# A change to a kernel

A Trainium2 kernel in raw Bass. Each change is traced through the code before it is run; then its result is given, and at the end why.

## The inputs

From the reference program:

~~~python
D_MODEL = 1024
BATCH = 1
SEQ = 512
DEPTH = 1
HEAD_DIM = 64
BRANCH_W = D_MODEL // 4
N_BRANCH = 4
N_HEADS = BRANCH_W // HEAD_DIM
SC_K = 3
SB_BLOCK = 128
SSM_GROUPS = 2
SSM_STATE = 64
SSM_CONV_K = 4
SSM_CHUNK = 256
SSM_CONV_DIM = BRANCH_W + 2 * SSM_GROUPS * SSM_STATE
MOBA_BLOCK = 256
MOBA_TOPK = 3
MOBA_QCHUNK = 128
SEQ_MULTIPLE = 256
FFN_HIDDEN = ((8 * D_MODEL + 3 * 256 - 1) // (3 * 256)) * 256
RMS_EPS = 1e-6
W_A_IN = 3 * BRANCH_W
W_B_IN = 3 * BRANCH_W
W_C_IN = BRANCH_W + SSM_CONV_DIM + N_HEADS
W_D_IN = 3 * BRANCH_W
W_G_IN = N_BRANCH * D_MODEL
IN_SPLITS = [W_A_IN, W_A_IN + W_B_IN, W_A_IN + W_B_IN + W_C_IN,
             W_A_IN + W_B_IN + W_C_IN + W_D_IN]
N_IN = W_A_IN + W_B_IN + W_C_IN + W_D_IN + W_G_IN
CHUNK = 64
EPS = 1e-6
ATT_HEADS = 16
ATT_KV_HEADS = 2
ATT_GROUP = ATT_HEADS // ATT_KV_HEADS
ATT_WIDTH = ATT_HEADS * HEAD_DIM
KV_WIDTH = ATT_KV_HEADS * HEAD_DIM
WINDOW = 128
WINDOW_CHUNKS = WINDOW // CHUNK
ROPE_THETA = 500000.0
def setup_inputs(seed=0):
    out = dict(first_inputs(seed))
    for name, value in second_inputs(seed + 1).items():
        if name != "x":
            out[name + "_2"] = value
    return out
def setup_inputs(seed=0):
    import zlib
    import numpy as np
    out = dict(_drawn_inputs(seed))
    spreads = {}
    factors = {'ssm_conv_b': 4.486,
     'ssm_norm_g': 6.155,
     'norm2_g': 4.616,
     'final_g': 2.75,
     'norm_g_2': 3.039,
     'b_merge_2': 24.563,
     'att_sinks_2': 64.0,
     'sg_b_2': 2.889,
     'sg_ln_g_2': 8.0,
     'sg_ln_b_2': 28.96}
    for name, (base, spread) in spreads.items():
        noise = np.random.default_rng([zlib.crc32(name.encode()), seed]).standard_normal(out[name].shape)
        drawn = base * np.exp(spread * noise) if base else spread * noise
        out[name] = __import__('jax').numpy.asarray(drawn.astype(out[name].dtype))
    for name, factor in factors.items():
        out[name] = (out[name] * factor).astype(out[name].dtype)
    return out
~~~

## The kernel

This version passes the check below. Parts that the changes do not touch are left out, as marked.

~~~python
import numpy as np
import concourse.bass as bass
from concourse import mybir
from contextlib import ExitStack
from dataclasses import dataclass
SEQ, DM = 512, 1024
P = 128
KD = DM // P
TT = SEQ // P
HEADS, DH = 4, 64
BW = HEADS * DH
FFN = 2816
# ... lines 13 to 22 left out
IN_QD = IN_DT + HEADS
# ... lines 24 to 55 left out
def build_program(nc, par_xt, cst1, cst2a, w_in, w_branch, w_o, w_gu, w_down, w_in2, sg_w, sg_b, ln_g,
# ... lines 57 to 62 left out
    with ctx:
# ... lines 64 to 67 left out
        def sem(name):
            if name not in sems:
                sems[name] = ctx.enter_context(nc.semaphore(name))
            return sems[name]
# ... lines 72 to 125 left out
        p_blocks = place("p_blocks", [P, 1280], Z0 + 90)
# ... lines 127 to 175 left out
        w_blocks = [place(f"w_blocks{i}", [P, 1024], Z0 + at) for i, at in enumerate((80, 98))]
        w_turned_p = [place(f"w_turned_p{i}", [P, 1024], Z0 + 68 + 4 * i) for i in range(2)]
# ... lines 178 to 213 left out
        wdt_in = place("wdt_in", [P, KD, HEADS], Z0 + 25)
        ident = c1[:, 0:128]
        u_incl = c1[:, 128:256]
        ones = c1[:, 256:384]
        neg_strict = c1[:, 384:512]
        negmask = c1[:, 512:640]
        warm = place("warm", [P, P], U0)[:, :]
        def pcol(name, i, n=1):
            return prm[:, PAR[name][0] + i:PAR[name][0] + i + n]
        rcol = sml[:, 4:8]
        dtv = sml[:, 8:24]
        dta = sml[:, 24:40]
        dts = sml[:, 40:56]
        dts2 = sml[:, 56:72]
        dtq = sml[:, 72:88]
        adt = sml[:, 88:104]
        adt_past = sml[:, 40:52]
        acs = sml[:, 104:120]
        ealog = sml[:, 120:124]
        fgng = sml[:, 124:132]
        mmx = sml[:, 132:136]
        mnm = sml[:, 136:140]
        mls = sml[:, 140:144]
        mrl = sml[:, 144:148]
        wnm = sml[:, 148:156]
        wls = sml[:, 156:164]
        wsum = sml[:, 72:88]
        wmx = sml[:, 8:72].rearrange("p (m h e i) -> p m h e i", m=8, h=2, e=2)
        ln_sum = sml[:, 172:176]
        ln_neg = sml[:, 176:180]
        ln_sq = sml[:, 180:184]
        lrs = sml[:, 228:232]
        row_sq = sml[:, 172:180].rearrange("p (t h) -> p t h", h=2)
        row_b = sml[:, 180:184]
        row_sq2 = sml[:, 184:186]
        half_c = sml[:, 232:252]
        G = [ctx.enter_context(nc.psum_tensor(f"gemm{i}", [P, 512], f32)) for i in range(4)]
        mix01 = ctx.enter_context(nc.psum_tensor("mix01", [P, 1024], f32))
        M = [mix01[:, 0:512], mix01[:, 512:1024]] + [ctx.enter_context(nc.psum_tensor(f"mix{i}", [P, 512], f32)) for i in (2, 3)]
        SQ0, SQ1, SQ2 = M[0:2], M[0:2], M[2:4]
        X_PIECES = (slice(0, 1), slice(1, 2), slice(2, 3), slice(3, 4), slice(4, 6), slice(6, 8))
        xt = par_xt[:, P:].rearrange("p (k s) -> p k s", k=KD)
        FIRST_IN = ("first_raw0", "first_raw1", "first_raw2", "raw_in0")
        WARM = 9
        STEPS = KD * TT
        BY_DMA = 12
        S_PE = 2 * BY_DMA
        W_AT = ((12,), (4, 20), (12,), (4, 20))
        W_END = STEPS + 5
        w_score = mix01[:, :].rearrange("p (h e c) -> p h e c", h=2, e=2)
        def w_min(v):
            return wnm[:, 4 * (v % 2):4 * (v % 2) + 4].rearrange("p (h e) -> p h e", h=2)
        def w_sums(v):
            return wsum[:, 8 * (v % 2):8 * (v % 2) + 8].rearrange("p (h e i) -> p h e i", h=2, e=2)
        def w_total(v):
            return wls[:, 4 * (v % 2):4 * (v % 2) + 4].rearrange("p (h e) -> p h e", h=2)
        def w_from(s):
            return P if s % TT == 0 else 0
        def za_tile(m):
            return za[:, m % 4, :] if m < 6 else za_last[:, m - 6, :]
        def as_f32(ap):
            return ap.bitcast(f32)
        def outer(row):
            return row.rearrange("p (c q) -> p c q", q=P)[:, 0::3, :]
        def halves(bank, row):
            return (outer(row), outer(bank[0:64, :])), (row[:, P:3 * P], bank[64:P, P:3 * P])
        def head_rows(h):
            return slice(64 * (h % 2), 64 * (h % 2) + 64)
        def array_halves(h, q, k):
            own, other = head_rows(h), head_rows(h + 1)
            return (q[own, h // 2, :], k[own, h // 2, :]), (qs[other, h // 2, :], ks[other, h // 2, :])
        def cols(w, c0, n, k0=0, k=KD):
            return w[k0 * P:(k0 + k) * P, bass.ds(c0, n)].rearrange("(k p) c -> p k c", p=P)
        def o2_block(k0, f, k=4):
            return w_o2[k0 // 4, f][:, k0 % 4:k0 % 4 + k]
        xs_rows = nc.dram_tensor("xs_rows", (SEQ, BW), f32, kind="Internal").ap()
        w_rows = nc.dram_tensor("w_rows", (2, P, 1024), f32, kind="Internal").ap()
        p_rows = nc.dram_tensor("p_rows", (2, P, 1280), f32, kind="Internal").ap()
        x2_rows = nc.dram_tensor("x2_rows", (SEQ, DM), f32, kind="Internal").ap()
        o2_sums = nc.dram_tensor("o2_sums", (4, P, 4, 512), f32, kind="Internal").ap()
        SUM_1, SUM_3, SUM_2, SUM_4 = range(4)
        N_A, N_VV = 12, 8
        ORDER = (0, 2, 3, 1)
        N_B = 16
        n_b0, n_c0 = N_A, N_A + N_B
        n_d0 = n_c0 + 4
        ffn_units = []
        _n, _h = n_d0, 0
        for part in FFN_PARTS:
            ffn_units.append((_n, part, _h))
            _n += part + 4
            _h += part
# ... lines 306 to 411 left out
        def _(sp):
# ... lines 413 to 422 left out
            def first_weights(q):
                sp.dma_start(raw[:, 0, 2 * q:2 * q + 2], cols(w_in, IN_XA, UC, 2 * q, 2)).then_inc(sem(FIRST_IN[q]), 16)
# ... lines 425 to 431 left out
                load_x(q + 2)
            for n, c in enumerate(a_cols):
                if n >= 1:
                    slot_free(n)
                    if c is None:
                        for i, cv in enumerate((IN_VD, IN_VB)):
                            load(n, cols(w_in, cv, UC, 4 * (n - N_VV), 4), raw[:, n % 2, i::2, :])
                    else:
                        load(n, cols(w_in, c, UC))
                if n == 7:
                    sp.wait_ge(sem("ya"), 2)
                    sp.wait_ge(sem("silu"), 4)
                    for half, whole in ((bmx, bm), (cmx, cm)):
                        for to in (0, 64):
                            sp.dma_start(half[to:to + 64, :], whole[64 - to:P - to, :]).then_inc(sem("bc_swapped"), 16)
                    sp.wait_ge(sem("x_turned"), 1)
                    for f in range(2):
                        for q in range(4):
                            sp.dma_start(xs_rows[:, f * P + 32 * q:f * P + 32 * q + 32].rearrange("(j a) b -> a j b", a=32),
                                         xs_turned[32 * q:32 * q + 32, f, :].rearrange("a (j b) -> a j b", b=32)).then_inc(sem("x_stored"), 16)
                    sp.wait_ge(sem("x_stored"), 128)
                    sp.dma_start(xdt[:, :, :], xs_rows.rearrange("(t p) c -> p t c", p=P)).then_inc(sem("rows_in"), 16)
                if n == 1:
                    sp.dma_start(c1[:, :], cst1).then_inc(sem("c1_in"), 16)
                    sp.dma_start(wdt_in[:, :, :], cols(w_in, IN_DT, HEADS)).then_inc(sem("wdt_in"), 16)
            def stream(n0, count, sources):
                with sp.Fori(0, count // 2) as i:
                    for j in range(2):
                        u, slot = 2 * i + j, (n0 + j) % 2
                        parts = sources(u, slot)
                        for src, _ in parts:
                            sp.lower_val(src.offset * 4)
                        sp.wait_ge(sem("lo_done"), 2 * u + 2 * (n0 - 1))
                        for src, dst in parts:
                            sp.dma_start(dst, src).then_inc(sem(f"raw_in{slot}"), 16)
            def tiles_of(w, c0, k0=0, k=KD, dst=raw, at=0):
                return lambda u, slot: (cols(w, u * UC + c0, UC, k0, k), dst[:, slot, at:at + k])
            def both(*of):
                return lambda u, slot: [f(u, slot) for f in of]
            def swap_rows(q, k):
                for half, whole in ((qs, q), (ks, k)):
                    for to in (0, 64):
                        sp.dma_start(half[to:to + 64, :, :], whole[64 - to:P - to, :, :]).then_inc(sem("swapped"), 16)
            def turned_through(i):
                sp.wait_ge(sem("p_turned"), i + 1)
                for f in range(4):
                    sp.dma_start(p_rows[i % 2].rearrange("(j a) (k c) -> a k j c", a=32, c=P)[:, :, :, 32 * f:32 * f + 32],
                                 p_blocks[32 * f:32 * f + 32, :].rearrange("a (k j b) -> a k j b", j=4, b=32)).then_inc(sem("p_stored"), 16)
                if 2 <= i < HEADS + 2:
                    sp.wait_ge(sem("mo_o"), i - 1)
                elif i >= HEADS + 2:
                    sp.wait_ge(sem("st_o"), i - HEADS - 1)
                sp.wait_ge(sem("p_stored"), 64 * (i + 1))
                sp.dma_start(p_t[i % 2][:, :], p_rows[i % 2]).then_inc(sem("p_in"), 16)
            TURNED_BEHIND = {3: 0, 4: 1, 5: 2, 6: 3, 7: 4, 9: 5, 10: 6, 12: 7}
            for q, br in enumerate(ORDER):
                for u in range(4):
                    n = n_b0 + 4 * q + u
                    slot_free(n)
                    load(n, cols(w_in, IN_G + br * DM + u * UC, UC))
                    load(n, cols(w_branch[br], u * UC, UC, 0, 2), raw_b[:, n % 2])
                    if n == n_b0 + 1:
                        sp.wait_ge(sem("yc_lo"), 2)
                        sp.wait_ge(sem("tile_free"), tiles_before(8))
                        swap_rows(qd, kd)
                    if n - n_b0 in TURNED_BEHIND:
                        turned_through(TURNED_BEHIND[n - n_b0])
                    if n == n_b0 + 5:
                        sp.wait_ge(sem("mo_s"), HEADS)
                        sp.wait_ge(sem("tile_free"), tiles_before(12))
                        swap_rows(qb, kb)
            stream(n_c0, 4, both(tiles_of(w_o, 0)))
            sp.wait_ge(sem("tile_done"), tiles_before(n_c0))
            for f, (n0, part, h0) in enumerate(ffn_units):
                half = part // 2
                stream(n0, part, lambda u, slot: [(cols(w_gu, (u + h0) * P + c, P), raw[:, slot, :, at:at + P])
                                                  for c, at in ((0, 0), (FFN, P))])
                def down_from(c0):
                    return both(tiles_of(w_down, c0, h0, half), tiles_of(w_down, c0, h0 + half, part - half, raw, half))
                if f < len(FFN_PARTS) - 1:
                    if f:
                        sp.wait_ge(sem("o_out"), 64)
                    else:
                        sp.wait_ge(sem("act_lo"), 2)
                    for i, (k0, side) in enumerate(((0, 0), (0, 1), (4, 1), (4, 0))):
                        sp.dma_start(blk_b[i][:, :, :], o2_block(k0 + 2 * f, side, 2)).then_inc(sem("wT_in"), 16)
                    stream(n0 + part, 4, down_from(0))
                    sp.wait_ge(sem("o2_sum"), 4 * f + 4)
                    for s, i in ((SUM_1, 2), (SUM_3, 1), (SUM_2, 0), (SUM_4, 3)):
                        sp.dma_start(o2_sums[s][:, 2 * f:2 * f + 2], blk_b[i][:, :, :]).then_inc(sem("o_out"), 16)
                    continue
                stream(n0 + part, 2, down_from(0))
                sp.wait_ge(sem("tile_done"), tiles_before(n0 + part))
                sp.dma_start(cs2[:, :, :], cst2a.rearrange("p (a s) -> p a s", a=2)).then_inc(sem("c2_in"), 16)
                stream(n0 + part + 2, 2, down_from(2 * UC))
            slot_free(n_e0)
            for k in (0, 4):
                load(n_e0, cols(w_in2, I2_K, UC, k, 4), raw[:, n_e0 % 2, k:k + 4])
            sp.wait_ge(sem("tile_done"), tiles_before(n_e0))
            sp.dma_start(wT[:, :, :], sg_w).then_inc(sem("wT_in"), 16)
            def stream_pairs(n0, first, second):
                with sp.Fori(0, 4) as p:
                    for j, (w, c0) in enumerate((first, second)):
                        slot = (n0 + j) % 2
                        src = cols(w, p * UC + c0, UC)
                        sp.lower_val(src.offset * 4)
                        sp.wait_ge(sem("lo_done"), 4 * p + 2 * (n0 + j - 1))
                        sp.dma_start(raw[:, slot], src).then_inc(sem(f"raw_in{slot}"), 16)
            def swap_rotary(p):
                sp.wait_ge(sem("tile_free"), tiles_before(n_qz + 2 * p) + 2)
                for r in (0, 64):
                    for a, b in ((0, 8), (8, 0)):
                        sp.dma_start(rope_t[r + a:r + a + 8, :, :], rope_s[r + b:r + b + 8, :, :]).then_inc(sem("rope_in"), 16)
            def store_turned(m):
                sp.wait_ge(sem("x_turned"), m + 2)
                if m:
                    sp.wait_ge(sem("x_stored"), 128 + 64 * m)
                for f in range(4):
                    sp.dma_start(x2_rows[:, m * P + 32 * f:m * P + 32 * f + 32].rearrange("(j a) b -> a j b", a=32),
                                 x_turned[m % 4][32 * f:32 * f + 32, :].rearrange("a (j b) -> a j b", b=32)).then_inc(sem("x_stored"), 16)
            def store_probs(v):
                sp.wait_ge(sem("w_tb"), v + 1)
# ... lines 554 to 564 stand in the diff
                load(n, cols(w_in2, (I2_ZA if j else I2_Q) + p * UC, UC))
            def load_wide(u):
                slot_free(n_vs + u)
                slot = raw[:, (n_vs + u) % 2].rearrange("p (k a) c -> p k (a c)", a=2)
                load(n_vs + u, cols(w_in2, I2_VS + u // 2 * 512, 512, 4 * (u % 2), 4), slot)
            load_qz(n_qz)
            load_qz(n_qz + 1)
            sp.wait_ge(sem("key_s"), 1)
            for a, b in ((0, 8), (8, 0)):
                for kv in range(2):
                    sp.dma_start(key_t[a:a + 8, kv, :], key_s[64 * kv + b:64 * kv + b + 8, :]).then_inc(sem("key_in"), 16)
            load_qz(n_qz + 2)
            swap_rotary(0)
            load_qz(n_qz + 3)
# ... lines 579 to 625 stand in the diff
            sp.dma_start(bsb[:, :, :].rearrange("p g i -> p (g i)"), sg_b.partition_broadcast(P)).then_inc(sem("c2_in"), 16)
            for u in range(1, 4):
                slot_free(n_ao + u)
                load(n_ao + u, cols(w_ao, u * UC, UC))
            stream(n_ga, 4, both(tiles_of(w_in2, I2_GA)))
            stream_pairs(n_uz, (w_in2, I2_U), (w_in2, I2_ZS))
            stream(n_gs, 4, both(tiles_of(w_in2, I2_GS)))
            sp.wait_ge(sem("mixed_ps"), KD)
            sp.wait_ge(sem("o_out"), 128)
            for f in range(2):
                sp.dma_start(blk_v[f][:, :, :], o2_sums[SUM_3] if f else o2_block(0, 0)).then_inc(sem("wT_in"), 16)
            stream(n_gs + 4, 2, both(tiles_of(w_so, 0)))
            sp.wait_ge(sem("tile_free"), tiles_before(n_gs + 4))
            sp.wait_ge(sem("wT_in"), 176)
            for i in range(2):
                sp.dma_start(blk_a[i][:, :, :], o2_sums[SUM_1][:, 2 * i:2 * i + 2]).then_inc(sem("wT_in"), 16)
            stream(n_gs + 6, 2, both(tiles_of(w_so, 2 * UC)))
            for i in range(2):
                slot_free(n_o2 + i)
                load(n_o2 + i, o2_block(4, 0) if i else o2_sums[SUM_4], wide(raw, (n_o2 + i) % 2))
            sp.wait_ge(sem("tile_done"), T_END)
            sp.wait_ge(sem("wT_in"), 208)
            sp.dma_start(blk_q[:, :, :], o2_sums[SUM_2]).then_inc(sem("wT_in"), 16)
            sp.dma_start(blk_w[R3][:, :, :], o2_block(4, 1)).then_inc(sem("wT_in"), 16)
            sp.wait_ge(sem("x_stored"), 128 + 64 * KD)
            for t in (2, 0, 1, 3):
                sp.dma_start(xr[t][:, :], x2_rows[t * P:(t + 1) * P, :]).then_inc(sem("rows_in"), 16)
            sp.wait_ge(sem("y2_sum"), KD)
            sp.dma_start(fg2b[:, :], fg2_row.partition_broadcast(P)).then_inc(sem("c2_in"), 16)
            for t, h, done, count in ((2, 0, "out_dve", 1), (2, 1, "out_act", 1), (3, 0, "out_dve", 2), (3, 1, "out_act", 2),
                                      (0, 0, "row_pre", 13), (0, 1, "out_dve", 3), (1, 1, "out_dve", 4)):
                sp.wait_ge(sem(done), count)
                sp.dma_start(out[t * P:(t + 1) * P, h * 512:(h + 1) * 512], xr[t][:, h * 512:(h + 1) * 512]).then_inc(sem("o_out"), 16)
            sp.wait_ge(sem("o_out"), 256)
        @block.gpsimd
        def _(pool):
            def rest(n, s, with_b=False, up=1):
                pool.wait_ge(sem("hi_done"), n + 1)
                if with_b:
                    a = lambda t: t[:, s].rearrange("p k c -> p (k c)")
                    nc.gpsimd.tensor_tensor(a(wlo_b), a(raw_b), as_f32(a(whi_b)), ALU.subtract)
                for j in range(2):
# ... lines 668 to 778 left out
        for h in range(HEADS):
# ... lines 780 to 792 left out
        def _(pe):
# ... lines 794 to 912 left out
            def st_acs():
                pe.wait_ge(sem("adt"), 1)
                mm(M[3][:, 0:TT * HEADS], u_incl, adt, start=True, stop=False)
                pe.wait_ge(sem("adt"), 2)
                mm(M[3][:, HEADS:TT * HEADS], ones, adt_past, start=False, stop=True).then_inc(sem("acs_ps"), 1)
# ... lines 918 to 930 left out
            def st_mh1(h):
# ... lines 932 to 935 left out
                for t in range(TT):
                    sums = acs[:, t * HEADS + h:t * HEADS + h + 1].broadcast_to((P, P))
# ... lines 938 to 978 left out
            def st_mo3(h):
                pe.wait_ge(sem("p_in"), 16 * (h + 1))
# ... lines 981 to 983 left out
            def st_st1(h):
                if h == 0:
                    pe.wait_ge(sem("tile_free"), tiles_before(12))
                    pe.wait_ge(sem("mo_e"), HEADS)
# ... lines 988 to 996 left out
            def st_st3(h):
                pe.wait_ge(sem("p_in"), 16 * (HEADS + h + 1))
                pe.wait_ge(sem("yb_lo" if h else "yd_lo"), h or HEADS)
# ... lines 1000 to 1014 left out
            for i in range(N_B):
# ... lines 1016 to 1018 left out
                for j in range(2):
                    T = tiles_before(n) + 2 * j
                    gemm_fm(T, n, s, hh, hl, KD, j * P, j == 0)
                    if i % 4 == 0 and j == 0:
                        pe.wait_ge(sem(("ya_lo", "yc_lo", "yd_lo", "yb_lo")[i // 4]), (2, 2, HEADS, HEADS)[i // 4])
# ... lines 1024 to 1093 left out
                    mm(M[i][:, :], ones_r[:, :], acc12h[i][:, :], start=True, stop=False)
                    last = mm(M[i][:, :], ones_r[:, :], acc12l[i][:, :], start=False, stop=True)
                last.then_inc(sem("norm_ps"), 1)
            unit_last_k(n_e0, hh, hl, KD, ("h_lo", 2 * KD))
            def turn_keys():
                pe.wait_ge(sem("R3"), 1)
                pe.wait_ge(sem("tile_free"), tiles_before(n_e0) + 2)
                for t in range(TT):
                    last = nc.tensor.transpose(M[2][:, t * P:(t + 1) * P], wpt[:, 0, t * P:(t + 1) * P], ident)
                last.then_inc(sem("r_ps"), 1)
            pos = [0]
            def keys_of(c):
                return (1,) if c == 0 else (0, 1)
            def w_scores(v):
                m = v // 2
                if v % 4 == 0:
                    pe.wait_ge(sem("q_ready"), v // 4 + 1)
                if v == 0:
                    pe.wait_ge(sem("k_ready"), 1)
                else:
                    pe.wait_ge(sem("w_read"), v)
                kv = m // 4
                for e in range(2):
                    for i in range(2):
                        n = 4 * (v % 2) + 2 * e + i
                        k0 = max(n - 2, 0)
                        lo = 64 * (k0 + 2 - n + i)
                        for h in range(2):
                            r = slice(64 * h, 64 * h + 64)
                            last = mm(w_score[64 * i:64 * i + 64, h, e, lo:192 + 64 * i], q2[r, m % 4, n * 64:n * 64 + 64],
                                      k2[r, kv, k0 * 64:n * 64 + 64], start=True, stop=True)
                last.then_inc(sem("w_ps"), 1)
            def w_turn(s):
                m, c = s // TT, s % TT
                pe.wait_ge(sem("w_p"), s + 1)
                if s > S_PE:
                    pe.wait_ge(sem("w_pt"), s - S_PE)
                for h in range(2):
                    for kb_ in keys_of(c):
                        last = nc.tensor.transpose(M[2][:, (2 * h + kb_) * P:(2 * h + kb_ + 1) * P],
                                                   wp[:, s % 3, h, kb_ * P:(kb_ + 1) * P], ident)
                last.then_inc(sem("w_t"), 1)
            def w_values(s):
                m, c = s // TT, s % TT
                if s < S_PE:
                    pe.wait_ge(sem("w_in"), 16 * (s // 2 + 1))
                    by_block = w_turned_p[s // 2 % 2].rearrange("p (f k b) -> p k f b", k=8, b=32)
                    turned = lambda k: by_block[:, s % 2 * 4 + k]
                else:
                    pe.wait_ge(sem("w_pt"), s - S_PE + 1)
                    turned = lambda k: wpt[:, s % 2, k * P:(k + 1) * P]
                if c == 0 and m >= 1:
                    pe.wait_ge(sem("w_o"), m)
                kv = m // 4
                for h in range(2):
                    for kb_ in keys_of(c):
                        last = mm(M[3][64 * h:64 * h + 64, c * P:(c + 1) * P], v2[:, c - 1 + kb_, kv * DH:(kv + 1) * DH],
                                  turned(2 * h + kb_),
                                  start=(kb_ == keys_of(c)[0]), stop=(kb_ == 1))
                last.then_inc(sem("w_v"), 1)
            def w_slot():
                i = pos[0]
                if i % 2 == 0:
                    if i < STEPS:
                        w_scores(i // 2)
                first = i - 4 if i % 2 == 0 else i - 5
                if (S_PE <= first < STEPS) if i % 2 == 0 else (0 <= first < S_PE):
                    w_values(first)
                    w_values(first + 1)
                if S_PE <= i - 2 < STEPS:
                    w_turn(i - 2)
                pos[0] += 1
            for p in range(4):
                n = n_qz + 2 * p
                for u in range(2):
                    for j in range(2):
                        gemm_fm(tiles_before(n + u) + j, n + u, (n + u) % 2, hh, hl, KD, j * P, j == 0,
                                hooks={at: w_slot for at in W_AT[2 * u + j]} if p else {4: sum_both} if u == 0 and j == 0 else None)
                        if p == 0 and u == 0 and j == 1:
                            turn_keys()
            for p in range(4):
                n = n_vs + p
                wide_unit(n, p % 2, tiles_before(n - p % 2), lambda t: w_slot())
            unit_last_k(n_ao, ath, atl, KD, ("at_lo", 0), hooks={2: w_slot})
            for p in range(1, 4):
                unit_fm(n_ao + p, ath, atl)
            def normed_2(xi, k):
                if xi < 3:
                    kt, tok = ((k, slice(0, HALF)), (k + 4, slice(0, HALF)), (k + 4, slice(HALF, SEQ)))[xi]
                    return hh[:, kt, tok], hl[:, kt, tok]
                if xi == 6:
# ... lines 1185 to 1249 left out
        def _(act):
# ... lines 1251 to 1274 left out
            act.dma_start(raw[:, 0, 0:2], cols(w_in, IN_XA, UC, 0, 2)).then_inc(sem(FIRST_IN[0]), 16)
# ... lines 1276 to 1338 left out
            def st_st1(h):
                act.preload_act_table_set(EXP_LN)
                act.wait_ge(sem("st_vec"), 3 * h + 1)
                act.wait_ge(sem("p_turned"), HEADS + h)
# ... lines 1343 to 1523 left out
                    seven_before(HIDDEN[f + 1][0])
                    sum_hi(HIDDEN[f + 1][0], S1)
                    continue
                split(n0 + part + 1)
                for m in range(KD):
                    n = n0 + part + m // 2
                    act.wait_ge(sem("tile_free"), tiles_before(n) + m % 2 + 1)
                    if m >= 2:
                        act.wait_ge(sem("acc"), KD + 2 * (m - 1))
                    fn(hh[:, m, :], xT[:, m, :], ACT.Copy, scale=fgng[:, m:m + 1]).then_inc(sem("h_hi"), 1)
                    if m % 2 and m < KD - 1:
                        split(n + 2)
                    fn(SQ1[m % 2][:, :], xT[:, m, :], ACT.Square)
                    fn(SQ2[m % 2][:, :], xT[:, m, :], ACT.Square, scale=pcol("fg", m)).then_inc(sem("sq12"), 1)
            split(n_e0 + 1)
            act.preload_act_table_set(EXP_LN)
            act.wait_ge(sem("norm_ps"), 2)
            link(fn(r1[:, :], M[0][:, :], ACT.Ln, scale=1.0 / DM, bias=pcol("eps", 0)))
            fn(r2[:, :], r1[:, :], ACT.Exp, scale=-1.0).then_inc(sem("rms12"), 1)
            act.wait_ge(sem("rms12"), 1)
            fn(r1[:, :], r1[:, :], ACT.Exp, scale=-0.5).then_inc(sem("rms12"), 1)
            act.wait_ge(sem("n3_var"), 1)
            rsqrt(r2[:, :], r2[:, :], DM).then_inc(sem("rms12"), 1)
            act.preload_act_table_set(EXP_TANH)
            split(n_qz + 1)
            act.wait_ge(sem("key_s"), 1)
            for a, b in ((0, 8), (8, 0)):
                for kv in range(2):
                    act.dma_start(key_t[64 + a:72 + a, kv, :], key_s[64 * kv + b:64 * kv + b + 8, :]).then_inc(sem("key_in"), 16)
            pos = [0]
            def w_exp(v):
                act.wait_ge(sem("w_nm"), v + 1)
                for e in range(2):
                    s = 2 * v + e
                    if s >= S_PE + 3:
                        act.wait_ge(sem("w_t"), s - 2 - S_PE)
                    elif s >= 3:
                        act.wait_ge(sem("w_tb"), (s - 3) // 2 + 1)
                    for h in range(2):
                        last = fn(wp[:, s % 3, h, w_from(s):], w_score[:, h, e, w_from(s):], ACT.Exp,
                                  bias=w_min(v)[:, h, e:e + 1], accum_out=w_sums(v)[:, h, e, 0:1])
                last.then_inc(sem("w_read"), 1)
# ... lines 1566 to 1571 stand in the diff
                    act.wait_ge(sem("w_v"), s - 1)
                if s % TT == 0:
                    for h in range(2):
                        last = fn(wpt[:, s % 2, (2 * h + 1) * P:(2 * h + 2) * P], M[2][:, (2 * h + 1) * P:(2 * h + 2) * P], ACT.Copy)
                else:
                    last = fn(wpt[:, s % 2, :], M[2][:, :], ACT.Copy)
                last.then_inc(sem("w_pt"), 1)
            def w_out(m):
                act.wait_ge(sem("w_o"), m + 1)
                fn(ath[:, m, :], att_t[:, :], ACT.Copy).then_inc(sem("at_hi"), 1)
            def w_slot():
# ... lines 1583 to 1588 stand in the diff
                    w_out((i - 7) // TT)
                pos[0] += 1
            def attention_gate(m):
                act.wait_ge(sem("tile_free"), tiles_before(n_qz + m // 2 * 2 + 1) + m % 2 + 1)
                if m >= 2:
                    act.wait_ge(sem("za"), m - 1)
                sigmoid(za_e[:, m % 2, :], za_tile(m)).then_inc(sem("za_e"), 1)
            for p in range(4):
                n = n_qz + 2 * p
                for u in range(2):
                    for j in range(2):
                        for _ in W_AT[2 * u + j] if p else ():
                            w_slot()
                        if j == 0 and p + u > 0:
                            split(n + u + 1)
                        if u == 1 and j == 1:
                            attention_gate(2 * p)
                        if u == 0 and j == 0 and p >= 1:
                            attention_gate(2 * p - 1)
            for p in range(4):
                split(n_vs + p + 1)
                for i in range(4):
                    w_slot()
                    if i == 1 and p == 0:
                        attention_gate(KD - 1)
            split(n_ao + 1)
            while pos[0] < W_END:
                w_slot()
            for t in range(TT):
                act.wait_ge(sem("tile_free"), tiles_before(n_vs + 4))
                fn(vg[:, t, :], vg[:, t, :], ACT.Gelu, accum_out=ln_sum[:, t:t + 1]).then_inc(sem("vs_act"), 1)
            act.wait_ge(sem("ln_var"), 1)
            for t in range(TT):
                if t:
                    act.wait_ge(sem("vs_act"), TT + t)
                fn(mix01[:, :], vg[:, t, :], ACT.Square, bias=ln_neg[:, t:t + 1], accum_out=ln_sq[:, t:t + 1]).then_inc(sem("vs_act"), 1)
            def keep_attention(m):
                T = tiles_before(n_ao) + m
                act.wait_ge(sem("tile_done"), T + 1)
                act.wait_ge(sem("tile_free"), T)
                fn(y2[:, m, :], bank_of(T)[:, :], ACT.Copy).then_inc(sem("tile_free"), 1)
            keep_attention(0)
# ... lines 1631 to 1767 left out
        def _(dve):
# ... lines 1769 to 1821 left out
            tt(wdt[:, :, 0:HEADS], wdt_in[:, :, :], pcol("g1", 0, KD).unsqueeze(2).broadcast_to((P, KD, HEADS)), ALU.mult)\
# ... lines 1823 to 1845 left out
            def st_dtT():
                dve.wait_ge(sem("dt_ps"), 2)
                by_head = dtv.rearrange("p (t h) -> p t h", h=HEADS)
                link(v.tensor_reduce(by_head, M[0][:, :].rearrange("p (t g c) -> p t c g", t=TT, g=4)[:, :, 0:HEADS, :], AX.X, ALU.add))
                tt(by_head, by_head, pcol("dtb", 0, 4).unsqueeze(1).broadcast_to((P, TT, HEADS)), ALU.add).then_inc(sem("dt_f"), 1)
# ... lines 1851 to 1865 left out
                stt(out=adt.rearrange("p (t h) -> p t h", h=HEADS), in0=dtv.rearrange("p (t h) -> p t h", h=HEADS), scalar=-1.0,
                    in1=ealog.unsqueeze(1).broadcast_to((P, TT, HEADS)), op0=ALU.mult, op1=ALU.mult).then_inc(sem("adt"), 1)
                dve.wait_ge(sem("adt"), 1)
                link(v.tensor_copy(adt_past[:, 0:HEADS], adt[:, 0:HEADS]))
                for m in range(1, TT - 1):
                    last = tt(adt_past[:, m * HEADS:(m + 1) * HEADS], adt_past[:, (m - 1) * HEADS:m * HEADS],
                              adt[:, m * HEADS:(m + 1) * HEADS], ALU.add)
# ... lines 1873 to 1875 left out
            def st_xsT():
                dve.wait_ge(sem("rows_in"), 16)
                for t in range(TT):
                    d = dtv[:, t * HEADS:(t + 1) * HEADS].unsqueeze(2).broadcast_to((P, HEADS, DH))
                    by_head = xdt[:, t, :].rearrange("p (h d) -> p h d", h=HEADS)
# ... lines 1881 to 1889 left out
            def st_mh1(h):
# ... lines 1891 to 1895 left out
                for n, (a, w) in enumerate(REG):
                    last = ts(dec[:, a:a + w], M[3][:, n * P:SEQ], acs[:, n * HEADS + h:n * HEADS + h + 1], 0.0,
# ... lines 1898 to 1923 left out
            def turn_blocks(probs, i):
                if i:
                    dve.wait_ge(sem("p_stored"), 64 * i)
                for n in range(TT):
                    for c in range(n, TT):
                        to, a = REG[n][0] + (c - n) * P, QREG[c][0] + n * P
                        last = v.transpose(p_blocks[:, to:to + P], probs[:, a:a + P])
# ... lines 1931 to 1987 left out
            def st_st2(h):
                dve.wait_ge(sem("st_act"), 4 * h + 4)
                turn_blocks(stl, HEADS + h)
# ... lines 1991 to 2260 left out
            tile_ready(T + 1)
            tt(wpt[:, 0, :], G[(T + 1) % 4][:, :], R[:, :], ALU.mult).then_inc(sem("tile_free"), 1)
            def mixing_weights():
                dve.wait_ge(sem("wT_in"), 144)
                v.memset(wT[64:P, :, 0:64], 0.0).then_inc(sem("wT_masked"), 1)
            def attention_consts():
                for h in range(2):
                    v.memset(w_blocks[0].rearrange("p (j k b) -> p k j b", j=4, b=32)[:, 2 * h], 0.0)
                v.memset(w_score[0:64, :, :, 192:256], NEG)
                v.memset(w_score[64:P, :, :, 0:64], NEG)
                for e in range(2):
                    last = ts(wmx[:, :, :, e, 1], pcol("sink", 0, 16).rearrange("p (m h) -> p m h", h=2), -1.0, None, ALU.mult)
                link(last)
            def finish_keys():
                dve.wait_ge(sem("key_in"), 128)
                dve.wait_ge(sem("tile_free"), tiles_before(n_e0) + 1)
                tt(k2[:, :, :], k2[:, :, :], key_t[:, :, :], ALU.add)
                dve.wait_ge(sem("r_ps"), 2)
                last = v.tensor_copy(v2[:, :, :].rearrange("p t c -> p (t c)"), M[2][:, :])
                last.then_inc(sem("k_ready"), 1)
                dve.wait_ge(sem("k_ready"), 1)
            pos = [0]
            def w_soft(v):
                m = v // 2
                dve.wait_ge(sem("w_ps"), v + 1)
                if v % 2 == 0:
                    for e in range(2):
                        last = nc.vector.reduce_max(wmx[:, m, :, e, 0], w_score[:, :, e, w_from(2 * v + e):], AX.X, negate=True)
                else:
                    last = nc.vector.reduce_max(wmx[:, m, :, :, 0], w_score[:, :, :, :], AX.X, negate=True)
                link(last)
                nc.vector.tensor_reduce(w_min(v), wmx[:, m], AX.X, ALU.min).then_inc(sem("w_nm"), 1)
            def w_norm(v):
                dve.wait_ge(sem("w_e"), v + 1)
                link(nc.vector.tensor_reduce(w_total(v), w_sums(v), AX.X, ALU.add))
                link(nc.vector.reciprocal(w_total(v), w_total(v)))
                for e in range(2):
                    s = 2 * v + e
                    for h in range(2):
                        p = wp[:, s % 3, h, w_from(s):]
                        last = ts(p, p, w_total(v)[:, h, e:e + 1], None, ALU.mult)
                    last.then_inc(sem("w_p"), 1)
            def w_blockwise(v_):
                dve.wait_ge(sem("w_p"), 2 * v_ + 2)
                if v_ >= 2:
                    dve.wait_ge(sem("w_stored"), 64 * (v_ - 1))
                blocks = w_blocks[v_ % 2].rearrange("p (j k b) -> p k j b", j=4, b=32)
                for s in (2 * v_, 2 * v_ + 1):
                    probs = wp[:, s % 3].rearrange("p h (k j b) -> p (h k) j b", j=4, b=32)
                    own = blocks[:, s % 2 * 4:s % 2 * 4 + 4]
                    if s % TT == 0:
                        for k in (1, 3):
                            last = v.transpose(own[:, k], probs[:, k])
                    else:
                        last = v.transpose(own, probs)
                last.then_inc(sem("w_tb"), 1)
            def w_out(m):
                dve.wait_ge(sem("w_v"), TT * (m + 1))
                tt(att_t[:, :], M[3][:, :], za_tile(m), ALU.mult).then_inc(sem("w_o"), 1)
            def w_rest(m):
                dve.wait_ge(sem("at_hi"), m + 1)
                tt(atl[:, m, :], att_t[:, :], as_f32(ath[:, m, :]), ALU.subtract).then_inc(sem("at_lo"), 1)
            def w_slot(between=None):
                i = pos[0]
                if i % 2 == 0:
                    if i < STEPS:
                        w_soft(i // 2)
                if between:
                    between()
                if i % 2 == 0:
                    if i < STEPS:
                        w_norm(i // 2)
                    if i < S_PE:
                        w_blockwise(i // 2)
                if i % TT == 3 and i >= 7:
                    w_out((i - 7) // TT)
                if i % TT == 0 and i >= 8:
                    w_rest((i - 8) // TT)
                pos[0] += 1
            def gate_attention(p):
                for m in (2 * p, 2 * p + 1):
                    dve.wait_ge(sem("za_e"), m + 1)
                    stt(out=za_tile(m), in0=za_e[:, m % 2, :], scalar=1.0, in1=za_tile(m), op0=ALU.add, op1=ALU.mult)\
                        .then_inc(sem("za"), 1)
                dve.wait_ge(sem("za"), 2 * p + 2)
            for p in range(4):
                n = n_qz + 2 * p
                def take_q(j):
                    T = tiles_before(n) + j
                    tile_ready(T)
                    tt(rope_s[:, j, :], bank_of(T)[:, :], cs2[:, 1, :], ALU.mult)
                    tt(rope_q[:, j, :], bank_of(T)[:, :], cs2[:, 0, :], ALU.mult).then_inc(sem("tile_free"), 1)
# ... lines 2353 to 2624 left out
def kernel(x, norm1_g, w_in, conv_a_w, ssm_conv_w, ssm_conv_b, ssm_dt_bias, ssm_a_log, ssm_d, ssm_norm_g, w_branch,
# ... lines 2626 to 2638 left out
    arrays = {
        "par_xt": np.concatenate([par, a(x)[0].T.reshape(KD, P, SEQ).transpose(1, 0, 2).reshape(P, KD * SEQ)], axis=1),
        "cst1": cst1, "cst2a": cst2a, "w_in": a(w_in)[0], "w_branch": a(w_branch)[0],
# ... lines 2642 to 2653 left out
~~~

## The check

Each version is built for the chip and then run in the instruction-level simulator with its race detector on. The run must end, and the outputs must be finite and agree with the reference within bounds. A version can fail by a data race, a semaphore race, a deadlock, NaN or inf, wrong values, a read of memory that it has not written, or a refusal by the build. The simulator fills memory that was never written with NaN and refuses most reads of bytes that still belong to an earlier tile.

## Change 1, to the kernel above

~~~diff
--- before.py
+++ after.py
@@ -554,11 +554,6 @@
                 for f in range(4):
                     sp.dma_start(w_rows[v % 2].rearrange("(j a) c -> a j c", a=32)[:, :, 256 * f:256 * f + 256],
                                  w_blocks[v % 2][32 * f:32 * f + 32, :].rearrange("a (j c) -> a j c", j=4)).then_inc(sem("w_stored"), 16)
-            def load_probs(v):
-                sp.wait_ge(sem("w_stored"), 64 * (v + 1))
-                if v >= 2:
-                    sp.wait_ge(sem("w_v"), 2 * v - 2)
-                sp.dma_start(w_turned_p[v % 2][:, :], w_rows[v % 2]).then_inc(sem("w_in"), 16)
             def load_qz(n):
                 slot_free(n)
                 p, j = divmod(n - n_qz, 2)
@@ -579,47 +574,36 @@
             load_qz(n_qz + 4)
             store_probs(0)
             swap_rotary(1)
-            load_probs(0)
             store_turned(0)
             load_qz(n_qz + 5)
             store_probs(1)
             store_turned(1)
-            load_probs(1)
             load_qz(n_qz + 6)
             store_probs(2)
-            load_probs(2)
             store_probs(3)
-            load_probs(3)
             swap_rotary(2)
             store_turned(2)
             load_qz(n_qz + 7)
             store_probs(4)
             store_turned(3)
-            load_probs(4)
             load_wide(0)
             store_probs(5)
-            load_probs(5)
             store_probs(6)
-            load_probs(6)
             swap_rotary(3)
             store_turned(4)
             load_wide(1)
             store_probs(7)
             store_turned(5)
-            load_probs(7)
             load_wide(2)
             store_probs(8)
             store_turned(6)
-            load_probs(8)
             load_wide(3)
             store_turned(7)
-            for v in (9, 10):
-                store_probs(v)
-                load_probs(v)
+            store_probs(9)
+            store_probs(10)
             slot_free(n_ao)
             load(n_ao, cols(w_ao, 0, UC))
             store_probs(11)
-            load_probs(11)
             sp.wait_ge(sem("w_v"), S_PE)
             sp.dma_start(lng[:, :], ln_g.partition_broadcast(P)).then_inc(sem("c2_in"), 16)
             sp.dma_start(lnb[:, :], ln_b.partition_broadcast(P)).then_inc(sem("c2_in"), 16)
@@ -1566,6 +1550,11 @@
                 for h in range(2):
                     last = fn(w_sums(v)[:, h, :, 1], w_min(v)[:, h, :], ACT.Exp, bias=pcol("sink", 2 * (v // 2) + h))
                 last.then_inc(sem("w_e"), 1)
+            def load_probs(v):
+                act.wait_ge(sem("w_stored"), 64 * (v + 1))
+                if v >= 2:
+                    act.wait_ge(sem("w_v"), 2 * v - 2)
+                act.dma_start(w_turned_p[v % 2][:, :], w_rows[v % 2]).then_inc(sem("w_in"), 16)
             def w_turned(s):
                 act.wait_ge(sem("w_t"), s + 1 - S_PE)
                 if s >= S_PE + 2:
@@ -1583,6 +1572,8 @@
                 i = pos[0]
                 if S_PE <= i - 2 < STEPS:
                     w_turned(i - 2)
+                if i % 2 and 3 <= i < S_PE + 3:
+                    load_probs((i - 3) // 2)
                 if i % 2 == 0 and i < STEPS:
                     w_exp(i // 2)
                 if i % TT == 3 and i >= 7:
~~~

### Trace

1. The diff, hunk by hunk.
   - Hunk 1 removes `load_probs` from the sync engine: the waits on `w_stored` and `w_v`, and the DMA from `w_rows[v % 2]` to `w_turned_p[v % 2]` that adds 16 to `w_in`.
   - Hunk 2 removes its twelve calls. The order of `store_probs`, `store_turned`, `load_qz`, `load_wide` and `swap_rotary` stays.
   - Hunk 3 defines the same function on the scalar engine, with the same waits and an `act.dma_start`.
   - Hunk 4 calls it in the scalar engine's `w_slot` for odd `i` with `3 <= i < S_PE + 3`, before `w_exp`.

2. Call coverage. `S_PE = 2 * BY_DMA` = 24, so `i` = 3, 5, ..., 25 gives v = 0, 1, ..., 11. All twelve loads are issued once, in order. The scalar engine runs slots up to `W_END` = 37, so none is missed. The shapes and the `w_in` total of 192 are unchanged. A plain fp32 copy may be issued from this queue, and the kernel already does so for `key_t`.

3. Consumer side. `w_values(s)` waits `w_in >= 16 * (s // 2 + 1)`. On the PE, odd `i` gives `first = i - 5`, so pair v is used at slot 2v+5. The load is issued at scalar slot 2v+3. For v = 0 these are slots 5 and 3, for v = 11 they are 27 and 25. The first read of `w_turned_p` stays behind its writer.

4. Reuse of `w_turned_p`: can load v overwrite tiles still being read? Load 2 waits `w_v >= 2`, which is after steps 0 and 1, the readers of tile 0. Load 11 waits for 20, after steps 18 and 19. The line `act.wait_ge(sem("w_v"), 2 * v - 2)` closes this.

5. Can the new blocking on the scalar engine make a cycle?
   - Scalar slot 3 needs store 0, which the sync engine issues after `load_qz(n_qz + 4)`. The split of unit `n_qz+2` is in p = 0, before any slot.
   - Slot 5 needs store 1, behind `load_qz(n_qz + 5)`. That needs unit `n_qz+3`, split after slot 0. `swap_rotary(1)` needs the tiles of `n_qz+2`, which embed PE slots 0 to 2 only.
   - Slot 11 needs store 4, behind `swap_rotary(2)` (PE slots 6 to 8) and `load_qz(n_qz + 7)` (unit `n_qz+5`, split after slot 6).
   - Slot 17 needs store 7, behind `swap_rotary(3)` (PE slots 12 to 14) and `load_wide(1)` (unit `n_qz+7`, split after slot 12).
   - Slot 25 needs store 11, behind the `n_ao` load, whose slot waits on unit `n_vs+2`, split before slot 22.
   - `w_v` for load v needs PE slot 2v+1, and its `w_in` came from a load issued at scalar slot 2v-1.

   These edges all point backwards. The body of `slot_free` and the placing of the `x_turned` increments are left out, so `store_turned` cannot be closed completely. No cycle is visible.

6. The waits that left the sync engine. It formerly ran store 0, wait `w_stored >= 64`, load 0, store 1, wait 128, load 1, and so on. `store_probs` itself waits only on `w_tb >= v + 1`. Now nothing on the sync engine waits on `w_stored` between stores.

7. DRAM `w_rows`: store v+2 and load v share the half `v % 2`. Take v = 0. Load 0 reads `w_rows[0]` from the scalar queue, and store 2 writes `w_rows[0]` from the sync queue. Is load 0 complete before store 2 starts?
   - Store 2 waits `w_tb >= 3`, raised by `w_blockwise(2)` in DVE slot 4.
   - That block waits `w_p >= 6` and `w_stored >= 64`. The latter proves that a store finished, and says nothing of the load.
   - `w_norm(2)` waits `w_e >= 3`, from `w_exp(2)` in scalar slot 4. That comes after the issue of load 0 in slot 3, but the scalar engine does not wait for `w_in`.
   - `w_soft(2)` waits `w_ps >= 3`, from PE slot 4. The wait on `w_in >= 16` is in PE slot 5, which is later.

   So the chain through `w_exp(2)` to store 2 passes the issue of load 0 and none passes its completion.

8. Do other sync-engine waits cover it? Before store 2 stand `swap_rotary(1)` (PE slots 0 to 2), `store_turned(0)`, `store_turned(1)`, `load_qz(n_qz + 5)` and `load_qz(n_qz + 6)`. The last concerns unit `n_qz+4`, split after scalar slot 3. Its weight buffer is freed by a unit that holds PE slots 0 to 2. None of these reaches PE slot 5. `w_out` on the DVE first waits on `w_v` in slot 7, too late. The printed lines hold no order between load 0 and store 2.

9. A middle trip, v = 4: load 4 is issued in scalar slot 11. Store 6 needs `w_tb >= 7`, hence PE slot 12, while `w_in >= 80` is awaited in PE slot 13. DVE slot 11 runs `w_out(1)`, which waits `w_v >= 8`, so steps 0 to 7 only, that is loads 0 to 3. The gap recurs.

10. What did the earlier placing supply? Both DMAs were issued from one queue in order. The Trainium skill's DMA page says that issue order on a queue does not prove completion, yet its read sides at least start in ring order. Now the two are on the SP and ACT rows, separate rings, and the same page gives the completion semaphore as the only ordering. A queue-order argument has nothing left to rest on.

11. `w_stored` now. Store 1 needs only `w_tb >= 2`, from `w_blockwise(1)`, which has no `w_stored` wait since `v_ >= 2` is false. Scalar slot 3 waits `w_stored >= 64` for store 0 while the four DMAs of store 1 may add to the same count. The same holds for the DVE wait of 64 in `w_blockwise(2)`. Completion increments of two stores can therefore mix, a semaphore hazard as well. Both stores share one issuing queue, as successive loads on `w_in` already did, so this is the less clear-cut of the two.

12. Weighing. Coverage, tile reuse and the visible wait graph hold. At least two orders are lost. The write of `w_rows[0]` by store 2 against the read by load 0 crosses queues, and no semaphore orders it on any schedule. The mixing on `w_stored` is second, within one queue. The forecast is a data race on `w_rows`, with the semaphore race as the alternative.

Verdict before the run: it fails with a data race (chance of passing: 14 in 100).

### Result

The version failed with a semaphore race.

~~~text
SemaphoreRace: SP (I-733) increments semaphore 139:w_stored from 64 to 80 and is not ordered after Activation (I-10988)'s wait for it >= 64, which can be met by SP (I-716) (incremented it to 16), SP (I-717) (incremented it to 32), SP (I-718) (incremented it to 48), SP (I-719) (incremented it to 64) and also by SP (I-717) (incremented it to 32), SP (I-718) (incremented it to 48), SP (I-719) (incremented it to 64) and this update: on hardware the wait may pass after either.
~~~

## Trying a fix

Step 11 found this: I-716 to I-719 are store 0's four increments to 64, I-733 is store 1's first, to 80, and I-10988 is load 0's wait. Steps 7 to 9 name the `w_rows` gap; successive `w_in` loads need the same guard.

~~~diff
--- before.py
+++ after.py
@@ -552,4 +552,8 @@
             def store_probs(v):
                 sp.wait_ge(sem("w_tb"), v + 1)
+                if v:
+                    sp.wait_ge(sem("w_stored"), 64 * v)
+                if v >= 2:
+                    sp.wait_ge(sem("w_in"), 16 * (v - 1))
                 for f in range(4):
                     sp.dma_start(w_rows[v % 2].rearrange("(j a) c -> a j c", a=32)[:, :, 256 * f:256 * f + 256],
@@ -1553,4 +1557,6 @@
             def load_probs(v):
                 act.wait_ge(sem("w_stored"), 64 * (v + 1))
+                if v:
+                    act.wait_ge(sem("w_in"), 16 * v)
                 if v >= 2:
                     act.wait_ge(sem("w_v"), 2 * v - 2)
~~~

Store v now follows all of store v - 1, and from v = 2 also the completion of load v - 2, which frees its half of `w_rows`. Load v follows load v - 1, so `w_in` counts cannot mix. No cycle is added: load v - 2 is issued in scalar slot 2v - 1, before the `w_exp(v)` that store v already needs. The remaining risk is an order with left-out users of the `w_turned_p` bytes. Chance of passing: 86 in 100.

The patched version passed the check.

The run confirms that the patched stores and loads pass together; the patched version was not run on a chip. The wait `sp.wait_ge(sem("w_stored"), 64 * v)` cures the reported fault and keeps the loads on the scalar engine. It gives up overlap between successive stores, and the `act.wait_ge(sem("w_in"), 16 * v)` line gives up overlap between successive loads. Neither `w_in` wait was tested alone, so the run does not show that the check requires either of them.

## Why change 1 failed

For a wait for at least a count, a further increment is safe when it is ordered after the wait, or after the increments that the wait counted. Before the change `load_probs(0)` ran on the sync engine between the two stores, and its `w_stored` wait drained the first.

A chip would be harmed too. The Trainium skill's DMA page says that two in-flight DMAs sharing a semaphore can fill a wait before the earlier one lands. Load 0 could read part of `w_rows[0]` before store 0 has written it.

The trace in hindsight. Step 11 found the mechanism, then set it aside: "Both stores share one issuing queue, as successive loads on `w_in` already did, so this is the less clear-cut of the two." Sharing a queue was taken as a mitigation, although step 10 had just said that issue order does not prove completion. The precedent from `w_in` was not traced and proves nothing about `w_stored`. Step 7 was also wrong to say that the wait `w_stored >= 64` in `w_blockwise(2)` "proves that a store finished": with stores 0 and 1 both in flight, a mix of their increments can meet it. Step 3 was too sure for the same reason: in the printed lines load 1 does not wait for load 0 to complete, so with both in flight a mix of their increments can meet the PE's wait `w_in >= 16` before all of load 0 has landed in `w_turned_p[0]`.

Step 12 then ranked the `w_rows` race first. By trip number the order is the reverse: the semaphore hazard needs only store 1 and load 0's wait, while the race on `w_rows[0]` needs store 2, behind `w_tb >= 3`.

That second hazard, load 0's read against store 2's write, is not in the message and was not run alone. The patched version orders the two: store 2 waits `w_in >= 16`, and load 1 can add to that count only after load 0 has completed.

To carry over. When a DMA's completion wait moves to another engine, check that the next DMA group on that semaphore is still ordered after the wait, or after the increments that the wait counts; a shared issuing queue does not separate their increments.
